# A change to a kernel

A Trainium2 kernel in Tile. Each change is traced through the code before it is run; then its result is given, and at the end why.

## The inputs

From the reference program:

~~~python
D_MODEL = 1024
BATCH = 1
SEQ = 256
DEPTH = 2
M_HEADS = 4
M_HEAD_DIM = 256
M_WIDTH = M_HEADS * M_HEAD_DIM
M_CHUNK = 128
CONV_WIDTH = 5
ATT_SLOTS = 8
ATT_HEAD_DIM = 64
ATT_PATTERNS = ((128, 1), (512, 4), (2048, 16))
N_PATTERNS = 3
ATT_HEADS = ATT_SLOTS * N_PATTERNS
ATT_WIDTH = ATT_HEADS * ATT_HEAD_DIM
ATT_OUT = ATT_SLOTS * ATT_HEAD_DIM
D_FF = -(-8 * D_MODEL // (3 * 256)) * 256
DN_ALPHA = (2 * DEPTH) ** 0.25
DN_BETA = (8 * DEPTH) ** -0.25
LN_EPS = 1e-5
NEG = -1e30
IN_SECTIONS = (2 * M_WIDTH, M_WIDTH, M_WIDTH, 4 * M_HEADS, 3 * ATT_WIDTH, 2 * D_MODEL)
N_IN = sum(IN_SECTIONS)
SSM_HEAD_DIM = 64
SSM_HEADS = D_MODEL // SSM_HEAD_DIM
SSM_WIDTH = SSM_HEADS * SSM_HEAD_DIM
SSM_GROUPS = 2
SSM_STATE = 128
SSM_CONV = 7
SSM_CHUNK = 128
ATTN_HEAD_DIM = 64
ATTN_HEADS = D_MODEL // ATTN_HEAD_DIM
ATTN_KV_HEADS = ATTN_HEADS // 4
ATTN_WIDTH = ATTN_HEADS * ATTN_HEAD_DIM
KV_WIDTH = ATTN_KV_HEADS * ATTN_HEAD_DIM
WINDOW = 128
ATTN_BLOCK = 128
def setup_inputs(seed=0):
    out = dict(first_inputs(seed))
    for name, value in second_inputs(seed + 1).items():
        if name != "x":
            out[name + "_2"] = value
    return out
def setup_inputs(seed=0):
    import zlib
    import numpy as np
    out = dict(_drawn_inputs(seed))
    spreads = {}
    factors = {'conv_w': 3.649,
     'conv_b': 64.0,
     'gn_w': 32.603,
     'b_ada': 3.549,
     'conv_b_2': 3.745,
     'attn_sink_2': 8.0,
     'ffn_conv_b_2': 8.0}
    for name, (base, spread) in spreads.items():
        noise = np.random.default_rng([zlib.crc32(name.encode()), seed]).standard_normal(out[name].shape)
        drawn = base * np.exp(spread * noise) if base else spread * noise
        out[name] = __import__('jax').numpy.asarray(drawn.astype(out[name].dtype))
    for name, factor in factors.items():
        out[name] = (out[name] * factor).astype(out[name].dtype)
    return out
~~~

## The kernel

This version passes the check below. Parts that the changes do not touch are left out, as marked.

~~~python
from contextlib import ExitStack
import numpy as np
import concourse.bass as bass
import concourse.tile as tile
from concourse import mybir
from concourse._compat import with_exitstack
F32 = mybir.dt.float32
F32R = mybir.dt.float32r
AF = mybir.ActivationFunctionType
ALU = mybir.AluOpType
AX = mybir.AxisListType
P = 128
T = 256
D = 1024
DFF = 2816
NF = DFF // P
DEPTH = 2
ALPHA = (2 * DEPTH) ** 0.25
LN_EPS = 1e-5
RMS_EPS = 1e-6
NEG = -1e30
PATTERNS = ((128, 1), (512, 4), (2048, 16))
LOOKAHEAD = 2
SHARED1 = {512: 3, 1024: 5, 2048: 14, 4096: 6}
SHARED2 = {512: 3, 1024: 4, 2048: 14, 3072: 6, 4096: 2}
C_ID, C_TU, C_TL, C_MK = 0, 128, 256, 384
N_CST = 384 + 512
SEC = {"sh1": 0, "sc1": 1, "g1": 2, "sh2": 3, "sc2": 4, "g2": 5}
def gqa_heads():
    order = []
    for base in (0, 8):
        for i in range(4):
            order += [base + i, base + 4 + i]
    return order
# ... lines 35 to 50 left out
def ffn1_chunks(l):
    out = [("w13", l, f) for f in range(NF)]
    out += [("w2", l, c) for c in range(11)]
    return out
def mixer2_chunks(l):
    out = [("z", l, 0, kh) for kh in range(2)]
    out += [("x", l, 4), ("x", l, 5), ("x", l, 0), ("k2", l), ("q2", l, 0), ("v2", l), ("x", l, 1), ("q2", l, 1),
           ("x", l, 2), ("q2", l, 2), ("x", l, 3), ("q2", l, 3)]
    out += [("z", l, 1, kh) for kh in range(2)]
    out += [("w_o2", l, c) for c in range(8)]
    return out
def ffn2_chunks(l):
    out = [("up", l, f) for f in range(NF)]
    out += [("down", l, c) for c in range(11)]
    return out
def ada_chunks(l, names):
    return [("ada", l, SEC[n], q) for n in names for q in range(4)]
def spread(main, extra, first, last):
    out = list(main[:first])
    n, m, done = last - first, len(extra), 0
    for i in range(first, last):
        out.append(main[i])
        while done < m * (i + 1 - first) // n:
            out.append(extra[done])
            done += 1
    return out + list(main[last:])
def make_plan():
    plan = ada_chunks(0, ["sc1", "sh1"])
    for l in range(DEPTH):
        plan += spread(mixer1_chunks(l), ada_chunks(l, ["g1", "sc2", "sh2"]), 20, 46)
        nxt = ada_chunks(l + 1, ["sc1", "sh1"]) if l + 1 < DEPTH else []
        plan += spread(ffn1_chunks(l), ada_chunks(l, ["g2"]) + nxt, 2, 26)
    for l in range(DEPTH):
        plan += mixer2_chunks(l) + ffn2_chunks(l)
    return plan
def w2_units(c):
    units = [(kt, hf) for hf in range(2) for kt in range(NF)]
    return units[4 * c:4 * c + 4]
def wo2_units(c):
    units = [(kt, hf) for kt in range(8, 16) for hf in range(2)]
    units += [(kt, hf) for hf in range(2) for kt in range(8)]
    return units[4 * c:4 * c + 4]
# ... lines 93 to 99 left out
    def pack(mat, kts, cols):
        a = mat.reshape(-1, P, mat.shape[-1])
        return a[kts][:, :, cols].transpose(1, 0, 2).reshape(P, -1)
    def pack2(mat, kts, cols):
        n = len(cols) // 2
        return np.concatenate([pack(mat, kts, cols[:n]), pack(mat, kts, cols[n:])], axis=1)
    def units(mat, us):
        a = mat.reshape(-1, P, 2, 512)
        return np.concatenate([a[kt, :, hf] for kt, hf in us], axis=1)
# ... lines 109 to 162 left out
    def cols(a):
        return a.reshape(DEPTH, -1, P).transpose(0, 2, 1)
    def taps(a):
        return a.reshape(DEPTH, a.shape[1], -1, P).transpose(0, 3, 2, 1).reshape(DEPTH, P, -1)
# ... lines 167 to 175 left out
    tri = np.triu(np.ones((P, P), np.float32))
# ... lines 177 to 182 left out
    for tt in range(2):
# ... lines 184 to 208 left out
def two_blocks_kernel(ctx: ExitStack, tc: tile.TileContext, a: dict, out: bass.AP, stop=None):
    nc = tc.nc
    V, S, G, PE = nc.vector, nc.scalar, nc.gpsimd, nc.tensor
    plan = make_plan()
    cp = ctx.enter_context(tc.tile_pool(name="const", bufs=1))
    wp = ctx.enter_context(tc.tile_pool(name="weights", bufs=2))
    bp = ctx.enter_context(tc.tile_pool(name="big", bufs=8))
    pools = ExitStack()
    cur = {"tp": pools.enter_context(tc.tile_pool(name="tmp1", bufs=2)), "shared": SHARED1}
    lin = ctx.enter_context(tc.tile_pool(name="lin", bufs=4, space=bass.MemoryType.PSUM))
    sm = ctx.enter_context(tc.tile_pool(name="sm", bufs=4, space=bass.MemoryType.PSUM))
    dp = ctx.enter_context(tc.tile_pool(name="dram", bufs=2, space=bass.MemoryType.DRAM))
    def big(name, dt=F32, shape=(P, 8, 256)):
        return bp.tile(list(shape), dt, tag="b8", name=name)
    def tmp(shape, name, dt=F32, bufs=None, parts=P):
        tp, shared = cur["tp"], cur["shared"]
        size = 4 * int(np.prod(shape))
        if size > 256:
            size = next(z for z in shared if z >= size)
            return tp.tile([parts] + list(shape), dt, tag=f"s{size}", name=name, bufs=shared[size])
        return tp.tile([parts] + list(shape), dt, tag=f"t{size}", name=name, bufs=8 if size < 256 else 10)
    def bank(name):
        return sm.tile([P, 512], F32, tag="sm", name=name)
    def lbank(name):
        return lin.tile([P, 512], F32, tag="lin", name=name)
    cst = cp.tile([P, N_CST], F32, name="cst")
    nc.sync.dma_start(cst, a["cst"])
    ident = cst[:, C_ID:C_ID + P]
    triU = cst[:, C_TU:C_TU + P]
    triL = cst[:, C_TL:C_TL + P]
    mk = cst[:, C_MK:C_MK + 512]
    ones = cp.tile([P, P], F32, name="ones")
    V.memset(ones, 1.0)
    mhalf = cp.tile([P, 8], F32, name="mhalf")
    V.memset(mhalf, -0.5)
    x = cp.tile([P, 2, D], F32, name="xres")
    nc.sync.dma_start(x, a["x"])
    cact = cp.tile([P, 8], F32, name="cact")
# ... lines 247 to 250 left out
    for l in range(DEPTH):
        t_ = cp.tile([P, a["pv1"].shape[2]], F32, name=f"pv1_{l}")
        nc.sync.dma_start(t_, a["pv1"][l])
        pv1.append(t_)
    for l in range(DEPTH):
        t_ = cp.tile([P, a["pv2"].shape[2]], F32, name=f"pv2_{l}")
        G.dma_start(t_, a["pv2"][l])
        pv2.append(t_)
        t_ = cp.tile([P, 96], F32, name=f"rw2_{l}")
        G.dma_start(t_, a["rows2"][l:l + 1, :].to_broadcast([P, 96]))
        rw2.append(t_)
    def rowbc(l, off, n, tag, bufs):
        t_ = tmp([n], tag)
        G.dma_start(t_, a["rows1"][l:l + 1, off:off + n].to_broadcast([P, n]))
        return t_
    tc0 = cp.tile([P, 8], F32, name="tc0")
    S.activation(tc0, cact, AF.Tanh, scale=0.5)
    V.scalar_tensor_tensor(tc0, tc0, 1.0, cact, ALU.add, ALU.mult)
    V.tensor_scalar(cact, tc0, 0.5, None, ALU.mult)
    def powm(dst, src, n):
        G.tensor_tensor(out=dst, in0=src, in1=mhalf[:, :n], op=ALU.pow)
    scrt = dp.tile([16, 512], F32, tag="scrt", name="scrt", bufs=1)
    skew = dp.tile([P, 16 * 512], F32, tag="skew", name="skew", bufs=1)
    def rel_table():
        oh = tmp([512], "oh", parts=33)
        rb = tmp([16], "relb", parts=33)
        G.dma_start(oh, a["onehot"])
        G.dma_start(rb, a["relb"])
        ps = bank("rel")
        PE.matmul(ps[0:16, :], rb, oh, start=True, stop=True)
        rt = tmp([512], "rt", parts=16)
        V.tensor_copy(rt, ps[0:16, :])
        G.dma_start(scrt, rt)
        G.dma_start(skew, scrt.rearrange("(o h) x -> o (h x)", o=1).to_broadcast([P, 16 * 512]))
# ... lines 285 to 317 left out
    def emit_load(i):
        d = plan[i]
        raw = wp.tile([P, 2048], F32, tag="raw", name="raw", bufs=3)
# ... lines 321 to 325 left out
        for j in range(2):
            src = raw[:, j * 1024:(j + 1) * 1024]
            hi = wp.tile([P, 1024], F32R, tag="hi", name="hi", bufs=5)
            lo = wp.tile([P, 1024], F32R, tag="lo", name="lo", bufs=5)
# ... lines 330 to 333 left out
    def ensure(n):
        while st["emitted"] < min(n, len(plan)):
            emit_load(st["emitted"])
            st["emitted"] += 1
    deferred = []
    def defer(n, fn):
        deferred.append([n, fn])
    def tick():
        for e in deferred:
            e[0] -= 1
        while True:
            e = next((e for e in deferred if e[0] <= 0), None)
            if e is None:
                break
            deferred.remove(e)
            e[1]()
    def flush():
        while deferred:
            tick()
    def chunk(*d):
        i = st["used"]
        while plan[i][0] == "ada":
            i += 1
        assert plan[i] == d, (plan[i], d)
        st["used"] = i + 1
        ahead, j = 0, i + 1
        while ahead < LOOKAHEAD and j < len(plan):
            ahead += plan[j][0] != "ada"
            j += 1
        ensure(j)
        return ready.pop(i)
    def mm3(outp, sh, sl, mh, ml, first, last):
        PE.matmul(outp, sh, mh, start=first, stop=False)
        PE.matmul(outp, sh, ml, start=False, stop=False)
        PE.matmul(outp, sl, mh, start=False, stop=last)
    def half_views(half, n):
        return tuple(t_.rearrange("p (k n) -> p k n", n=n) for t_ in half)
# ... lines 371 to 386 left out
        def run(k, half, tt):
            hi, lo = half_views(half, 512)
            for i in range(2):
                kt = k + i
                sl = []
                for t_ in u:
                    v = t_[:, kt, :]
                    sl.append(v.rearrange("p (i r) -> p r i", r=2)[:, tt, :] if perm else v[:, tt * P:(tt + 1) * P])
                PE.matmul(outs[tt], sl[0], hi[:, i, :], start=kt == 0, stop=False)
                PE.matmul(outs[tt], sl[0], lo[:, i, :], start=False, stop=False)
                PE.matmul(outs[tt], sl[1], hi[:, i, :], start=False, stop=kt == 7)
        parts = [(k0 + 2 * j, half) for k0, w in ws for j, half in enumerate(w)]
# ... lines 399 to 406 left out
    def lin_units(ws, u, outs, first, last):
        def run(us, half, tt):
            hi, lo = half_views(half, 512)
            for i, (kt, hf) in enumerate(us):
                acth, actl = u(kt)
                o = outs[hf, tt]
                sh, sl = acth[:, tt * P:(tt + 1) * P], actl[:, tt * P:(tt + 1) * P]
                PE.matmul(o, sh, hi[:, i, :], start=kt == first, stop=False)
                PE.matmul(o, sh, lo[:, i, :], start=False, stop=False)
                PE.matmul(o, sl, hi[:, i, :], start=False, stop=kt == last)
        parts = [(us[2 * j:2 * j + 2], half) for w, us in ws for j, half in enumerate(w)]
# ... lines 418 to 421 left out
        else:
            for us, half in parts:
                for tt in range(2):
                    run(us, half, tt)
    def transpose_to(src, dst, scale, bias, tt):
        tk = slice(tt * P, (tt + 1) * P)
        for g in range(2):
# ... lines 429 to 448 left out
    def new_u():
        uh = big("uh", F32R)
        ul = big("ul", F32R)
        return uh, ul
    def norm_stats(tt, hf, stats):
        V.bn_stats(stats[:, tt, hf, :], x[:, tt, hf * 512:(hf + 1) * 512])
    def layer_norm(stats, tt, gr=None, br=None):
        mv = tmp([2], "lnmv")
        rs = tmp([1], "lnrs")
        V.bn_aggr(mv, stats[:, tt, :, :].rearrange("p a b -> p (a b)"))
        V.tensor_scalar(rs, mv[:, 1:2], LN_EPS, None, ALU.add)
        powm(rs, rs, 1)
        if gr is None:
            V.tensor_scalar(x[:, tt, :], x[:, tt, :], mv[:, 0:1], rs, ALU.subtract, ALU.mult)
        else:
            V.scalar_tensor_tensor(x[:, tt, :], x[:, tt, :], mv[:, 0:1], gr, ALU.subtract, ALU.mult)
            V.scalar_tensor_tensor(x[:, tt, :], x[:, tt, :], rs, br, ALU.mult, ALU.add)
    def affine(l, which):
        gr = rowbc(l, 6 * D + which * 2 * D, D, "gb", 1)
        for tt in range(2):
            G.tensor_tensor(out=x[:, tt, :], in0=x[:, tt, :], in1=gr, op=ALU.mult)
        br = rowbc(l, 6 * D + which * 2 * D + D, D, "gb", 1)
        for tt in range(2):
            G.tensor_tensor(out=x[:, tt, :], in0=x[:, tt, :], in1=br, op=ALU.add)
# ... lines 473 to 485 left out
    def norm_u(stats, coef):
        u = new_u()
        with tc.high_priority():
            for tt in range(2):
                layer_norm(stats, tt)
                transpose_to(x[:, tt, :], u, *coef, tt)
        return u
    def log1p_exp_neg(xin, n, tag):
# ... lines 494 to 498 left out
        S.activation(e, e, AF.Exp, scale=-1.0)
# ... lines 500 to 507 left out
        return p
    def small_weights(src, n, tag):
        raw = tmp([8 * n], tag + "r", bufs=1)
        hi = tmp([8 * n], tag + "h", F32R, bufs=1)
        lo = tmp([8 * n], tag + "l", F32R, bufs=1)
        G.dma_start(raw, src)
        S.activation(hi, raw, AF.Copy)
        V.tensor_tensor(lo, raw, hi.bitcast(F32), ALU.subtract)
        return hi.rearrange("p (k n) -> p k n", k=8), lo.rearrange("p (k n) -> p k n", k=8)
    def small_lin(w, u, n):
        hi, lo = w
        zt = bank("smz")
        for kt in range(8):
            mm3(zt[0:n, :T], hi[:, kt, :], lo[:, kt, :], u[0][:, kt, :], u[1][:, kt, :], kt == 0, kt == 7)
        zs_ = tmp([T], "smzs", parts=n)
        V.tensor_copy(zs_, zt[0:n, :T])
        ps = bank("smt")
        for tt in range(2):
            PE.transpose(ps[:, tt * n:(tt + 1) * n], zs_[:, tt * P:(tt + 1) * P], ident[0:n, 0:n])
        return ps
    def conv_silu(ps, nt, cw, cb, ntap, ct0, dst):
        acc = tmp([nt, T], "cacc")
        m = ntap // 2
# ... lines 531 to 543 left out
        S.activation(th, acc, AF.Tanh, scale=0.5)
        V.scalar_tensor_tensor(dst, th, 1.0, acc, ALU.add, ALU.mult)
    def mixer1(l, u):
# ... lines 547 to 566 left out
        def gates_b():
            cu = bank("cum")
            for e, terms in ((0, ((triU, 0),)), (2, ((ones, 0), (triU, 2))), (3, ((triL, 3),)),
                             (1, ((ones, 3), (triL, 1)))):
                for i, (lt, s) in enumerate(terms):
                    PE.matmul(cu[:, 4 * e:4 * e + 4], lt, ls[:, 4 * s:4 * s + 4], start=i == 0,
                              stop=i == len(terms) - 1)
            V.tensor_copy(bcum, cu[:, 0:16])
            V.tensor_tensor(gg.rearrange("p (e h) -> p e h", h=4), z4[:, :, 0, :],
                            bcum.rearrange("p (e h) -> p e h", h=4), ALU.subtract)
        def gates_c():
            tr = bank("gtr")
            for tt in range(2):
                PE.transpose(tr[0:8, tt * P:(tt + 1) * P], gg[:, tt * 8:tt * 8 + 8], ident)
            gr = tmp([T], "gr8", parts=8)
            V.tensor_copy(gr, tr[0:8, :T])
            scr = dp.tile([8, T], F32, tag="scrg", name="scrg")
            G.dma_start(scr, gr)
            G.dma_start(grow, scr.rearrange("(o h) t -> o h t", o=1).to_broadcast([P, 8, T]))
# ... lines 586 to 590 left out
        def att_values(g):
            vb = [lbank("avl"), lbank("avl")]
            for kh in range(2):
                lin_mv([(4 * kh, chunk("a_v", l, g, kh))], u, vb, perm=True)
                tick()
            v = vt[:, g] if g < 2 else vt2
            for tt in range(2):
                S.activation(v[:, tt, :], vb[tt], AF.Copy)
            va.append(v)
# ... lines 600 to 602 left out
        def head(h, qT, kT, v):
            hc = (h % 2) * 256
            s = {}
            def scores():
# ... lines 607 to 611 left out
                E = tmp([2, 2, T], "mE")
# ... lines 613 to 643 left out
            def trans():
                tr = bank("mpt")
                for tt in range(2):
                    for c in range(2):
                        PE.transpose(tr[:, c * T + tt * P:c * T + (tt + 1) * P], s["p"][:, tt, c * P:(c + 1) * P],
                                     ident)
                pt = tmp([2, T], "mPT")
                S.activation(pt, tr.rearrange("p (c t) -> p c t", c=2), AF.Copy)
                s["pt"] = pt
# ... lines 653 to 672 left out
            def fin():
                tr = bank("mht")
                for c in range(2):
                    for tt in range(2):
                        PE.transpose(tr[:, c * T + tt * P:c * T + (tt + 1) * P], s["hg"][:, tt, c * P:(c + 1) * P],
                                     ident)
                for c in range(2):
                    ct = 2 * h + c
                    S.activation(ya[0][:, ct, :], tr[:, c * T:(c + 1) * T], AF.Copy, scale=gnh[:, ct:ct + 1])
                    V.scalar_tensor_tensor(ya[1][:, ct, :], tr[:, c * T:(c + 1) * T], gnh[:, ct:ct + 1],
                                           ya[0][:, ct, :].bitcast(F32), ALU.mult, ALU.subtract)
            for i, fn in enumerate((scores, trans, pv_, fin)):
                defer(1 + i, fn)
        for hp in range(2):
# ... lines 687 to 690 left out
            for tt in range(2):
                S.activation(oth[:, tt, hp * 512:(hp + 1) * 512], ob[tt], AF.Tanh, scale=0.5)
            vb = [lbank("mvl"), lbank("mvl")]
            for kh in range(2):
# ... lines 695 to 697 left out
            for tt in range(2):
                S.activation(v[:, tt, :], vb[tt], AF.Copy)
            for h in (2 * hp, 2 * hp + 1):
                qk = []
                for i, nm in enumerate(("m_q", "m_k")):
                    ps, = lin_st(chunk(nm, l, h), u)
                    t_ = tmp([2, T], nm, bufs=2)
                    conv_silu(ps, 2, conv_w, conv_b, 5, 8 * i + 2 * h, t_)
                    qk.append(t_)
                    tick()
                head(h, qk[0], qk[1], v)
                if h < 3:
                    att_values(h)
        ybt = big("yb", F32R)
        yb = (ybt[:, 0:4], ybt[:, 4:8])
        def slots(j, qk):
# ... lines 714 to 717 left out
            def score(i):
                def run():
                    h0 = 64 * i
                    for tt in range(2):
                        e = 2 * tt + i
                        b_ = tmp([512], "abias")
                        nc.sync.dma_start(b_, a["bt"][2 * j + i][:, tt, :])
                        sp = bank("as")
                        q = [qk[g][h0:h0 + 64, 0, tt * P:(tt + 1) * P] for g in range(3)]
                        PE.matmul(sp[:, 0:T], q[0], qk[0][h0:h0 + 64, 1, :], start=True, stop=True)
                        for g in (1, 2):
                            c0 = 128 + 128 * g
                            PE.matmul(sp[:, c0:c0 + P], q[g], qk[g][h0:h0 + 64, 1, tt * P:(tt + 1) * P],
                                      start=True, stop=True)
                        pt = tmp([512], "aP", bufs=4)
                        V.tensor_tensor_reduce(pt, sp, b_, -1.0, -2 * NEG, ALU.add, ALU.min,
                                               nm[:, e:e + 1])
                        S.activation(pt, pt, AF.Exp, scale=-1.0, bias=nm[:, e:e + 1], accum_out=sums[:, e:e + 1])
                        s[i, tt] = pt
                return run
            def trans():
                V.reciprocal(r, sums)
                for i in range(2):
                    for tt in range(2):
# ... lines 742 to 745 left out
                        if tt:
                            S.activation(pt, tr, AF.Copy)
                        else:
                            V.tensor_copy(pt, tr)
                        s["t", i, tt] = pt
            def pv_():
# ... lines 752 to 761 left out
                V.tensor_tensor(os_, o[:, 0:256].rearrange("p (e d) -> p e d", d=64),
                                r.rearrange("p (e o) -> p e o", o=1).to_broadcast([P, 4, 64]), ALU.mult)
                s["o"] = os_.rearrange("p e d -> p (e d)")
            def fin():
                tr = bank("aot")
                for tt in range(2):
                    PE.transpose(tr[:, tt * P:(tt + 1) * P], s["o"][:, tt * P:(tt + 1) * P], ident)
                src = tr[:, 0:T].rearrange("p (r i) -> p r i", r=2)
                dh = yb[0][:, j, :].rearrange("p (i r) -> p r i", r=2)
                dl = yb[1][:, j, :].rearrange("p (i r) -> p r i", r=2)
                S.activation(dh, src, AF.Copy)
                V.tensor_tensor(dl, src, dh.bitcast(F32), ALU.subtract)
            for n_, fn in ((1, score(0)), (2, score(1)), (3, trans), (4, pv_), (5, fin)):
                defer(n_, fn)
        for j in range(4):
            qk = [tmp([2, T], "aqk") for _ in range(3)]
            for g in range(3):
                ps, = lin_st(chunk("a_qk", l, j, g), u)
                src = ps.rearrange("p (c i r) -> p c r i", c=2, r=2)
                dst = qk[g].rearrange("p c (r i) -> p c r i", r=2)
                S.activation(dst[:, 0], src[:, 0], AF.Copy, scale=0.125)
                V.tensor_copy(dst[:, 1], src[:, 1])
                tick()
            slots(j, qk)
        gab = []
        for c in range(8):
            if c % 4 == 0:
                gab.append(big("gab", shape=(P, 4, 2, T)))
            ps, = lin_st(chunk("gab", l, c), u)
            S.activation(gab[c // 4][:, c % 4].rearrange("p x t -> p (x t)"), ps, AF.Tanh, scale=0.5)
            tick()
        flush()
        for c in range(2):
            for i, ps in enumerate(lin_st(chunk("w_b", l, c), yb, nk=4)):
                gb = gab[c][:, 2 * i:2 * i + 2, 1, :]
                V.scalar_tensor_tensor(gb, gb, 1.0, ps.rearrange("p (c t) -> p c t", c=2), ALU.add, ALU.mult)
        m = new_u()
        for c in range(4):
# ... lines 800 to 804 left out
            mh, ml = (t_[:, 2 * c:2 * c + 2, :] for t_ in m)
            S.activation(mh, ga, AF.Copy)
            V.tensor_tensor(ml, ga, mh.bitcast(F32), ALU.subtract)
        stats = tmp([2, 2, 6], "lnst")
# ... lines 809 to 814 left out
    def residual(yo, hf, gr, stats):
        c = slice(hf * 512, (hf + 1) * 512)
        with tc.high_priority():
            for tt in range(2):
                t_ = tmp([512], "rest")
                V.scalar_tensor_tensor(t_, yo[tt], 0.5, gr[:, c], ALU.mult, ALU.mult)
                V.scalar_tensor_tensor(x[:, tt, c], x[:, tt, c], ALPHA, t_, ALU.mult, ALU.add)
                norm_stats(tt, hf, stats)
    def ff_tiles():
        hs = [big("ffh", F32R) for _ in range(3)]
        ls_ = [big("ffl", F32R) for _ in range(3)]
        return lambda kt: (hs[kt // 8][:, kt % 8, :], ls_[kt // 8][:, kt % 8, :])
    def ffn_in(kind, l, u, tail):
        for f in range(NF):
            tail(f, lin_st(chunk(kind, l, f), u)[0])
    def ffn_out(kind, l, act, done):
        outs = {(hf, tt): lbank("ffo") for hf in range(2) for tt in range(2)}
        for c in range(9):
            lin_units([(chunk(kind, l, c), w2_units(c))], act, outs, 0, NF - 1)
            if c == 5:
                done(0, [outs[0, 0], outs[0, 1]])
        lin_units([(chunk(kind, l, c), w2_units(c)) for c in (9, 10)], act, outs, 0, NF - 1)
        done(1, [outs[1, 0], outs[1, 1]])
    def ffn1(l, u):
        act = ff_tiles()
        def tail(f, ps):
            th = tmp([T], "fth")
            S.activation(th, ps[:, :T], AF.Tanh, scale=0.5)
            V.scalar_tensor_tensor(th, th, 1.0, ps[:, :T], ALU.add, ALU.mult)
            gt = tmp([T], "fgt")
            V.tensor_tensor(gt, th, ps[:, T:], ALU.mult)
            fh, fl = act(f)
            S.activation(fh, gt, AF.Copy)
            V.tensor_tensor(fl, gt, fh.bitcast(F32), ALU.subtract)
        ffn_in("w13", l, u, tail)
# ... lines 850 to 853 left out
    for tt in range(2):
# ... lines 855 to 876 left out
        for tt in range(2):
# ... lines 878 to 882 left out
    cur["tp"] = ctx.enter_context(tc.tile_pool(name="tmp2", bufs=2, reuse_waits="tile"))
    cur["shared"] = SHARED2
    def rms_sum(tt, hf, ss):
        j = tmp([512], "rsq")
        S.activation(j, x[:, tt, hf * 512:(hf + 1) * 512], AF.Square, accum_out=ss[:, tt, hf:hf + 1])
    def rms_rstd(ss, tt):
        rs = tmp([1], "rrs")
        V.tensor_tensor(rs, ss[:, tt, 0:1], ss[:, tt, 1:2], ALU.add)
        V.tensor_scalar(rs, rs, 1.0 / D, RMS_EPS, ALU.mult, ALU.add)
        powm(rs, rs, 1)
        return rs
    def rms_u(ss, w):
        xn = big("xn", shape=(P, 2, D))
        u = new_u()
        with tc.high_priority():
            for tt in range(2):
                rs = rms_rstd(ss, tt)
                V.tensor_scalar(xn[:, tt, :], x[:, tt, :], rs, None, ALU.mult)
                transpose_to(xn[:, tt, :], u, w, None, tt)
        return u
    def mixer2(l, u):
        pv, rw = pv2[l], rw2[l]
        conv_w, conv_b = pv[:, 24:108], pv[:, 108:120]
        snh = tmp([8], "snh")
        V.tensor_scalar(snh, pv[:, 16:24], 0.5, None, ALU.mult)
        dtb, alog, dsk, sink = rw[:, 0:32], rw[:, 32:64], rw[:, 64:80], rw[:, 80:96]
        nsink = tmp([16], "nsink")
        V.tensor_scalar(nsink, sink, -1.0, None, ALU.mult)
        wd = small_weights(a["wdt"][l], 32, "wd")
        dps = small_lin(wd, u, 32)
        dr = tmp([2, 32], "dtr")
        V.tensor_tensor(dr, dps[:, 0:64].rearrange("p (t n) -> p t n", t=2),
                        dtb.rearrange("p (o n) -> p o n", o=1).to_broadcast([P, 2, 32]), ALU.add)
        drf = dr.rearrange("p t n -> p (t n)")
        lp = log1p_exp_neg(drf, 64, "ld")
        dt = tmp([2, 32], "dt")
        dtf = dt.rearrange("p t n -> p (t n)")
        V.scalar_tensor_tensor(dtf, drf, 0.0, lp, ALU.max, ALU.add)
        ea = tmp([32], "ea")
        S.activation(ea, alog, AF.Exp)
        adt = tmp([2, 32], "adt")
        V.scalar_tensor_tensor(adt, dt, -1.0, ea.rearrange("p (o n) -> p o n", o=1).to_broadcast([P, 2, 32]),
                               ALU.mult, ALU.mult)
        ac = tmp([2, 32], "ac")
        nac = tmp([2, 32], "nac")
        scr = dp.tile([32, T], F32, tag="scra", name="scra")
        def acum():
            cu = bank("acu")
            for tt, d, terms in ((0, 0, ((triU, 0),)), (1, 0, ((ones, 0), (triU, 1))), (1, 1, ((triL, 1),)),
                                 (0, 1, ((ones, 1), (triL, 0)))):
                o = cu[:, tt * 32 + d * 16:tt * 32 + d * 16 + 16]
                for i, (lt, s) in enumerate(terms):
                    PE.matmul(o, lt, adt[:, s, d * 16:d * 16 + 16], start=i == 0, stop=i == len(terms) - 1)
            cv = cu[:, 0:64].rearrange("p (t n) -> p t n", t=2)
            V.tensor_copy(ac, cv)
            V.tensor_scalar(nac, cv, -1.0, None, ALU.mult)
        def arows():
            tr = bank("atr")
            for tt in range(2):
                PE.transpose(tr[0:32, tt * P:(tt + 1) * P], ac[:, tt, :], ident)
            ar = tmp([T], "ar32", parts=32)
            V.tensor_copy(ar, tr[0:32, :T])
            G.dma_start(scr, ar)
        xs = big("xs", shape=(P, 2, D))
        ysb = big("ysb", shape=(P, 2, D))
        zs = big("zs", shape=(P, 2, D))
        bc = {}
        cb = {}
        mixs = []
        mixa = (big("mixah", F32R), big("mixal", F32R))
        def cb_prep(g):
            def run():
                ps = bank("cb")
                for s in range(2):
                    PE.matmul(ps[:, s * T:(s + 1) * T], bc[4][:, g, s * P:(s + 1) * P], bc[5][:, g, :],
                              start=True, stop=True)
                t_ = tmp([2, 384], "cbt", bufs=2)
                def masked(dst, src, tri):
                    V.scalar_tensor_tensor(dst, src, 0.25, tri, ALU.mult, ALU.mult)
                masked(t_[:, 0, 0:128], ps[:, 0:128], triU)
                S.activation(t_[:, 0, 128:256], ps[:, 128:256], AF.Copy, scale=0.25)
                masked(t_[:, 0, 256:384], ps[:, 384:512], triU)
                S.activation(t_[:, 1, 0:128], ps[:, 256:384], AF.Copy, scale=0.25)
                masked(t_[:, 1, 128:256], ps[:, 384:512], triL)
                masked(t_[:, 1, 256:384], ps[:, 0:128], triL)
                cb[g] = t_
            return run
        def xs_trans(i, xt):
            def run():
                tr = bank("xst")
                for tt in range(2):
                    for c in range(2):
                        PE.transpose(tr[:, tt * T + c * P:tt * T + (c + 1) * P], xt[:, c, tt * P:(tt + 1) * P], ident)
                cs = slice(i * 256, (i + 1) * 256)
                S.activation(xs[:, :, cs], tr.rearrange("p (t c) -> p t c", t=2), AF.Copy, scale=0.5)
            return run
        rows = scr.rearrange("(d h) t -> d h t", d=2)
        def ssd_quarter(i):
            s = {}
            def mats(h):
                def run():
                    hh = h % 2
                    if hh == 0:
                        rt = tmp([2, 2, T], "arow")
                        for d in range(2):
                            G.dma_start(rt[:, d], rows[d:d + 1, h:h + 2, :].to_broadcast([P, 2, T]))
                        s["rt"] = rt
                    rt = s["rt"]
                    g = h // 8
                    dd = tmp([2, 384], "sD")
                    V.tensor_scalar(dd[:, 0, 0:256], rt[:, 0, hh, :], nac[:, 0, h:h + 1], 0.0, ALU.add, ALU.min)
                    V.tensor_scalar(dd[:, 0, 256:384], rt[:, 0, hh, P:], nac[:, 1, h:h + 1], 0.0, ALU.add, ALU.min)
                    V.tensor_scalar(dd[:, 1, 0:256], rt[:, 1, hh, :], nac[:, 1, 16 + h:17 + h], 0.0, ALU.add, ALU.min)
                    V.tensor_scalar(dd[:, 1, 256:384], rt[:, 1, hh, :P], nac[:, 0, 16 + h:17 + h], 0.0, ALU.add,
                                    ALU.min)
                    S.activation(dd, dd, AF.Exp)
                    m = tmp([2, T], "sM", bufs=3)
                    t_ = tmp([2, P], "sT")
                    c = cb[g]
                    V.scalar_tensor_tensor(m[:, 0, :], dd[:, 0, 0:256], dt[:, 0, h:h + 1], c[:, 0, 0:256],
                                           ALU.mult, ALU.mult)
                    V.scalar_tensor_tensor(m[:, 1, :], dd[:, 1, 0:256], dt[:, 1, 16 + h:17 + h], c[:, 1, 0:256],
                                           ALU.mult, ALU.mult)
                    V.scalar_tensor_tensor(t_[:, 0, :], dd[:, 1, 256:384], dt[:, 0, 16 + h:17 + h], c[:, 1, 256:384],
                                           ALU.mult, ALU.mult)
                    V.scalar_tensor_tensor(t_[:, 1, :], dd[:, 0, 256:384], dt[:, 1, h:h + 1], c[:, 0, 256:384],
                                           ALU.mult, ALU.mult)
                    V.tensor_tensor(m[:, 0, :P], m[:, 0, :P], t_[:, 0, :], ALU.add)
                    V.tensor_tensor(m[:, 1, P:], m[:, 1, P:], t_[:, 1, :], ALU.add)
                    s[h] = m
                return run
            def prod(h):
                def run():
                    if h % 4 == 0:
                        s["y"] = bank("sy")
                    m = s.pop(h)
                    for tt in range(2):
                        o = s["y"][:, tt * T + (h % 4) * 64:tt * T + (h % 4) * 64 + 64]
                        for c in range(2):
                            PE.matmul(o, m[:, c, tt * P:(tt + 1) * P], xs[:, c, h * 64:(h + 1) * 64],
                                      start=c == 0, stop=c == 1)
                    if h % 4 == 3:
                        cs = slice(i * 256, (i + 1) * 256)
                        for tt in range(2):
                            V.tensor_tensor(ysb[:, tt, cs].rearrange("p (h d) -> p h d", d=64),
                                            xs[:, tt, cs].rearrange("p (h d) -> p h d", d=64),
                                            dsk[:, 4 * i:4 * i + 4].rearrange("p (h o) -> p h o", o=1)
                                            .to_broadcast([P, 4, 64]), ALU.mult)
                        V.tensor_tensor(ysb[:, :, cs], ysb[:, :, cs], s["y"].rearrange("p (t c) -> p t c", t=2),
                                        ALU.add)
                return run
            fns = [mats(4 * i)]
            for h in range(4 * i, 4 * i + 4):
                if h < 4 * i + 3:
                    fns.append(mats(h + 1))
                fns.append(prod(h))
            return fns
        def group_norm(g):
            def run():
                cs = slice(g * 512, (g + 1) * 512)
                ss = tmp([2], "gss")
                for tt in range(2):
                    V.tensor_tensor(ysb[:, tt, cs], ysb[:, tt, cs], zs[:, tt, cs], ALU.mult)
                    j = tmp([512], "rest")
                    S.activation(j, ysb[:, tt, cs], AF.Square, accum_out=ss[:, tt:tt + 1])
                V.tensor_scalar(ss, ss, 0.25 / 512, RMS_EPS, ALU.mult, ALU.add)
                powm(ss, ss, 2)
                for tt in range(2):
                    V.tensor_scalar(ysb[:, tt, cs], ysb[:, tt, cs], ss[:, tt:tt + 1], None, ALU.mult)
            return run
        def group_trans(g):
            def run():
                for ct in range(4 * g, 4 * g + 4):
                    ps = bank("gtr2")
                    for tt in range(2):
                        PE.transpose(ps[:, tt * P:(tt + 1) * P], ysb[:, tt, ct * P:(ct + 1) * P], ident)
                    hi, lo = (t_[:, ct, :] for t_ in mixs)
                    S.activation(hi, ps[:, :T], AF.Copy, scale=snh[:, ct:ct + 1])
                    V.scalar_tensor_tensor(lo, ps[:, :T], snh[:, ct:ct + 1], hi.bitcast(F32), ALU.mult, ALU.subtract)
            return run
        kk = tmp([2, T], "m_q")
        vv = tmp([2, 256], "m_k")
        qts = {}
        def attn(c):
            s = {}
            wts = {}
            def load(i):
                def run():
                    wts[i] = tmp([2, 384], "wtab")
                    src = bass.AP(tensor=skew.tensor, offset=skew.offset + (4 * c + 2 * i) * 512 + 127,
                                  ap=[[16 * 512 - 1, P], [512, 2], [1, 384]])
                    nc.sync.dma_start(wts[i], src)
                return run
            nm = tmp([8], "qnm")
# ... lines 1077 to 1079 left out
            def score(i):
                def run():
                    hd = 4 * c + i
                    h0 = 64 * (i % 2)
                    kt = c // 2
                    sp = bank("qs")
                    pt = tmp([2, T], "qP", bufs=4)
                    for tt in range(2):
                        PE.matmul(sp[:, tt * T:(tt + 1) * T], qt[h0:h0 + 64, i // 2, tt * P:(tt + 1) * P],
                                  kk[h0:h0 + 64, kt, :], start=True, stop=True)
                    for tt in range(2):
                        e = 2 * i + tt
                        w0 = 128 - 128 * tt
                        V.tensor_tensor_reduce(pt[:, tt, :], sp[:, tt * T:(tt + 1) * T], wts[i // 2][:, i % 2, w0:w0 + 256], -1.0,
                                               nsink[:, hd:hd + 1], ALU.add, ALU.min, nm[:, e:e + 1])
                        S.activation(pt[:, tt, :], pt[:, tt, :], AF.Exp, scale=-1.0, bias=nm[:, e:e + 1],
                                     accum_out=sums[:, e:e + 1])
                    s[i] = pt
                return run
            def trans(i):
                def run():
                    tr = bank("qtr")
                    for tt in range(2):
                        for k in range(2):
                            PE.transpose(tr[:, k * T + tt * P:k * T + (tt + 1) * P], s[i][:, tt, k * P:(k + 1) * P],
                                         ident)
                    pt = tmp([2, T], "qPT", bufs=4)
                    if i % 2:
                        S.activation(pt, tr.rearrange("p (k t) -> p k t", k=2), AF.Copy)
                    else:
                        V.tensor_copy(pt, tr.rearrange("p (k t) -> p k t", k=2))
                    s["t", i] = pt
                return run
            def pv_():
# ... lines 1114 to 1121 left out
                V.tensor_tensor(es, nm.rearrange("p (i t) -> p i t", t=2),
                                sink[:, 4 * c:4 * c + 4].rearrange("p (i o) -> p i o", o=1).to_broadcast([P, 4, 2]),
                                ALU.add)
                S.activation(es, es, AF.Exp)
                V.tensor_tensor(r, es.rearrange("p i t -> p (i t)"), sums, ALU.add)
                V.reciprocal(r, r)
                os_ = tmp([2, 4, 64], "qos")
                for tt in range(2):
                    V.tensor_tensor(os_[:, tt], o[:, tt * 256:(tt + 1) * 256].rearrange("p (i d) -> p i d", d=64),
                                    r.rearrange("p (i t) -> p t i", t=2)[:, tt, :].rearrange("p (i o) -> p i o", o=1)
                                    .to_broadcast([P, 4, 64]), ALU.mult)
                s["o"] = os_
            def fin():
                tr = bank("qot")
                for i in range(2):
                    for tt in range(2):
                        PE.transpose(tr[:, i * T + tt * P:i * T + (tt + 1) * P],
                                     s["o"][:, tt, 2 * i:2 * i + 2, :].rearrange("p i d -> p (i d)"), ident)
                src = tr.rearrange("p (i t) -> p i t", i=2)
                hi, lo = (t_[:, 2 * c:2 * c + 2, :] for t_ in mixa)
                S.activation(hi, src, AF.Copy)
                V.tensor_tensor(lo, src, hi.bitcast(F32), ALU.subtract)
            return [load(0), score(0), load(1), score(1), trans(0), score(2), trans(1), score(3), trans(2), trans(3), pv_, fin]
        xbc = {}
        def x_tail(i, ps):
            xt = tmp([2, T], "xbc" if i < 4 else f"xbc{i}")
            conv_silu(ps, 2, conv_w, conv_b, 7, 2 * i, xt)
            if i >= 4:
                bc[i] = xt
            else:
                queue.insert(0, xs_trans(i, xt))
                queue.extend(ssd_quarter(i))
        def q_tail(c, ps):
            qt = tmp([2, T], "q2t")
            S.activation(qt, ps.rearrange("p (c t) -> p c t", c=2), AF.Copy, scale=0.125)
            qts[c] = qt
        queue = []
        aqueue = []
        def pump(n, m=0):
            for _ in range(n):
                if queue:
                    queue.pop(0)()
            for _ in range(m):
                if aqueue:
                    aqueue.pop(0)()
        def do_z(hf):
            zb = [lbank("zl"), lbank("zl")]
            if hf == 0:
                lin_mv([(4 * kh, chunk("z", l, hf, kh)) for kh in range(2)], u, zb)
            else:
                for kh in range(2):
                    lin_mv([(4 * kh, chunk("z", l, hf, kh))], u, zb)
                    pump(2, 4)
            for tt in range(2):
                t_ = tmp([512], "rest")
                S.activation(t_, zb[tt], AF.Tanh, scale=0.5)
                V.scalar_tensor_tensor(zs[:, tt, hf * 512:(hf + 1) * 512], t_, 1.0, zb[tt], ALU.add, ALU.mult)
        def st(kind, *d):
            return lin_st(chunk(kind, l, *d), u)[0]
# ... lines 1181 to 1186 left out
        ps = st("x", 0)
# ... lines 1188 to 1190 left out
        ps = st("k2")
        S.activation(kk, ps.rearrange("p (c t) -> p c t", c=2), AF.Copy)
        pump(3)
        q_tail(0, st("q2", 0))
# ... lines 1195 to 1197 left out
        for tt in range(2):
            o = vb[:, tt * 256:(tt + 1) * 256]
            for j, half in enumerate(w):
                hi, lo = half_views(half, 256)
                for i in range(4):
# ... lines 1203 to 1206 left out
                    PE.matmul(o, sl, hi[:, i, :], start=False, stop=kt == 7)
        S.activation(vv, vb.rearrange("p (t c) -> p t c", t=2), AF.Copy)
        aqueue.extend(attn(0))
        pump(2, 4)
# ... lines 1211 to 1216 left out
        do_z(1)
        mixs += [big("mixsh", F32R), big("mixsl", F32R)]
        pump(0, len(aqueue))
        outs = {(hf, tt): lbank("wo2") for hf in range(2) for tt in range(2)}
        act = lambda kt: tuple(t_[:, kt % 8, :] for t_ in (mixs if kt < 8 else mixa))
        group_norm(0)()
        group_trans(0)()
        for c in range(4):
            lin_units([(chunk("w_o2", l, c), wo2_units(c))], act, outs, 8, 7)
            pump(-(-len(queue) // (4 - c)))
        group_norm(1)()
        group_trans(1)()
        ss = tmp([2, 2], "rss")
        def add(hf):
            with tc.high_priority():
                for tt in range(2):
                    xc = x[:, tt, hf * 512:(hf + 1) * 512]
                    V.tensor_tensor(xc, xc, outs[hf, tt], ALU.add)
                    rms_sum(tt, hf, ss)
# ... lines 1236 to 1241 left out
    def ffn2(l, u):
# ... lines 1243 to 1245 left out
        def tail(f, ps):
            acc = tmp([T], "fgt")
            g0 = ps[:, :T]
            S.activation(acc, g0, AF.Identity, scale=cw[:, 3 * f + 1:3 * f + 2], bias=cb_[:, f:f + 1])
            V.scalar_tensor_tensor(acc[:, 1:], g0[:, :T - 1], cw[:, 3 * f:3 * f + 1], acc[:, 1:], ALU.mult, ALU.add)
            V.scalar_tensor_tensor(acc[:, :T - 1], g0[:, 1:], cw[:, 3 * f + 2:3 * f + 3], acc[:, :T - 1],
                                   ALU.mult, ALU.add)
            th = tmp([T], "fth")
            S.activation(th, acc, AF.Tanh, scale=0.5)
            V.scalar_tensor_tensor(th, th, 1.0, acc, ALU.add, ALU.mult)
            gt = tmp([T], "fgu")
            V.tensor_tensor(gt, th, ps[:, T:], ALU.mult)
            fh, fl = act(f)
            S.activation(fh, gt, AF.Copy)
            V.tensor_tensor(fl, gt, fh.bitcast(F32), ALU.subtract)
        ffn_in("up", l, u, tail)
        ss = tmp([2, 2], "rss")
        def done(hf, yo):
            with tc.high_priority():
                for tt in range(2):
                    xc = x[:, tt, hf * 512:(hf + 1) * 512]
                    V.scalar_tensor_tensor(xc, yo[tt], 0.5, xc, ALU.mult, ALU.add)
                    rms_sum(tt, hf, ss)
# ... lines 1269 to 1271 left out
    for tt in range(2):
# ... lines 1273 to 1284 left out
    for tt in range(2):
        V.scalar_tensor_tensor(x[:, tt, :], x[:, tt, :], rms_rstd(ss, tt), fw, ALU.mult, ALU.mult)
        nc.sync.dma_start(out[tt * P:(tt + 1) * P, :], x[:, tt, :])
def kernel(**inputs):
# ... lines 1289 to 1293 left out
    for name, arr in host.items():
        arrays[f"in_{name}_dram"] = arr
        aps[name] = nc.dram_tensor(f"in_{name}_dram", arr.shape, mybir.dt.from_np(arr.dtype),
                                   kind="ExternalInput").ap()
    o = nc.dram_tensor("out_0_dram", (T, D), F32, kind="ExternalOutput").ap()
# ... lines 1299 to 1303 left out
~~~

## The check

Each version is built for the chip and then run in the instruction-level simulator with its race detector on. The run must end, and the outputs must be finite and agree with the reference within bounds. A version can fail by a data race, a semaphore race, a deadlock, NaN or inf, wrong values, a read of memory that it has not written, or a refusal by the build. The simulator fills memory that was never written with NaN and refuses most reads of bytes that still belong to an earlier tile. Tile gives a tile its slot at its first write; tiles of one tag take their slots in the order in which the code first writes them, while other ready work may be reordered; a deadlock over slots is found when the kernel is built.

## Change 1, to the kernel above

~~~diff
--- before.py
+++ after.py
@@ -943,7 +943,6 @@
             ar = tmp([T], "ar32", parts=32)
             V.tensor_copy(ar, tr[0:32, :T])
             G.dma_start(scr, ar)
-        xs = big("xs", shape=(P, 2, D))
         ysb = big("ysb", shape=(P, 2, D))
         zs = big("zs", shape=(P, 2, D))
         bc = {}
@@ -973,9 +972,24 @@
                 for tt in range(2):
                     for c in range(2):
                         PE.transpose(tr[:, tt * T + c * P:tt * T + (c + 1) * P], xt[:, c, tt * P:(tt + 1) * P], ident)
-                cs = slice(i * 256, (i + 1) * 256)
-                S.activation(xs[:, :, cs], tr.rearrange("p (t c) -> p t c", t=2), AF.Copy, scale=0.5)
+                xq = tmp([2, 256], "xq")
+                S.activation(xq, tr.rearrange("p (t c) -> p t c", t=2), AF.Copy, scale=0.5)
+                if i % 2 == 0:
+                    xds[i // 2] = big("xd", shape=(P, 2, 2, 2, 256))
+                xd = xds[i // 2][:, i % 2]
+                for d in range(2):
+                    for tt in range(2):
+                        w_ = dt[:, tt, 16 * d + 4 * i:16 * d + 4 * i + 4].rearrange("p (h o) -> p h o", o=1)
+                        V.tensor_tensor(xd[:, d, tt].rearrange("p (h d) -> p h d", d=64),
+                                        xq[:, tt].rearrange("p (h d) -> p h d", d=64), w_.to_broadcast([P, 4, 64]),
+                                        ALU.mult)
+                for tt in range(2):
+                    G.tensor_tensor(out=ysb[:, tt, i * 256:(i + 1) * 256].rearrange("p (h d) -> p h d", d=64),
+                                    in0=xq[:, tt].rearrange("p (h d) -> p h d", d=64),
+                                    in1=dsk[:, 4 * i:4 * i + 4].rearrange("p (h o) -> p h o", o=1)
+                                    .to_broadcast([P, 4, 64]), op=ALU.mult)
             return run
+        xds = {}
         rows = scr.rearrange("(d h) t -> d h t", d=2)
         def ssd_quarter(i):
             s = {}
@@ -989,45 +1003,34 @@
                         s["rt"] = rt
                     rt = s["rt"]
                     g = h // 8
-                    dd = tmp([2, 384], "sD")
-                    V.tensor_scalar(dd[:, 0, 0:256], rt[:, 0, hh, :], nac[:, 0, h:h + 1], 0.0, ALU.add, ALU.min)
-                    V.tensor_scalar(dd[:, 0, 256:384], rt[:, 0, hh, P:], nac[:, 1, h:h + 1], 0.0, ALU.add, ALU.min)
-                    V.tensor_scalar(dd[:, 1, 0:256], rt[:, 1, hh, :], nac[:, 1, 16 + h:17 + h], 0.0, ALU.add, ALU.min)
-                    V.tensor_scalar(dd[:, 1, 256:384], rt[:, 1, hh, :P], nac[:, 0, 16 + h:17 + h], 0.0, ALU.add,
-                                    ALU.min)
-                    S.activation(dd, dd, AF.Exp)
-                    m = tmp([2, T], "sM", bufs=3)
-                    t_ = tmp([2, P], "sT")
-                    c = cb[g]
-                    V.scalar_tensor_tensor(m[:, 0, :], dd[:, 0, 0:256], dt[:, 0, h:h + 1], c[:, 0, 0:256],
-                                           ALU.mult, ALU.mult)
-                    V.scalar_tensor_tensor(m[:, 1, :], dd[:, 1, 0:256], dt[:, 1, 16 + h:17 + h], c[:, 1, 0:256],
-                                           ALU.mult, ALU.mult)
-                    V.scalar_tensor_tensor(t_[:, 0, :], dd[:, 1, 256:384], dt[:, 0, 16 + h:17 + h], c[:, 1, 256:384],
-                                           ALU.mult, ALU.mult)
-                    V.scalar_tensor_tensor(t_[:, 1, :], dd[:, 0, 256:384], dt[:, 1, h:h + 1], c[:, 0, 256:384],
-                                           ALU.mult, ALU.mult)
-                    V.tensor_tensor(m[:, 0, :P], m[:, 0, :P], t_[:, 0, :], ALU.add)
-                    V.tensor_tensor(m[:, 1, P:], m[:, 1, P:], t_[:, 1, :], ALU.add)
+                    m = tmp([2, 384], "sM")
+                    for d, o, n, src in ((0, 0, 256, 0), (0, 256, 128, 1), (1, 0, 256, 1), (1, 256, 128, 0)):
+                        t0 = 0 if n == 256 else 128 * (1 - d)
+                        S.activation(m[:, d, o:o + n], rt[:, d, hh, t0:t0 + n], AF.Exp,
+                                     bias=nac[:, src, 16 * d + h:16 * d + h + 1])
+                    V.scalar_tensor_tensor(m, m, 1.0, cb[g], ALU.min, ALU.mult)
                     s[h] = m
                 return run
             def prod(h):
                 def run():
                     if h % 4 == 0:
                         s["y"] = bank("sy")
-                    m = s.pop(h)
+                    m, xd = s.pop(h), xds[i // 2][:, i % 2]
                     for tt in range(2):
                         o = s["y"][:, tt * T + (h % 4) * 64:tt * T + (h % 4) * 64 + 64]
-                        for c in range(2):
-                            PE.matmul(o, m[:, c, tt * P:(tt + 1) * P], xs[:, c, h * 64:(h + 1) * 64],
-                                      start=c == 0, stop=c == 1)
+                        parts = []
+                        for d in range(2):
+                            for c in range(2):
+                                if d == 0 and c > tt or d == 1 and c < tt:
+                                    continue
+                                whole = c == d
+                                l0 = tt * P if whole else 256
+                                parts.append((m[:, d, l0:l0 + P], xd[:, d, c]))
+                        for k, (lt, xv) in enumerate(parts):
+                            PE.matmul(o, lt, xv[:, (h % 4) * 64:(h % 4) * 64 + 64], start=k == 0,
+                                      stop=k == len(parts) - 1)
                     if h % 4 == 3:
                         cs = slice(i * 256, (i + 1) * 256)
-                        for tt in range(2):
-                            V.tensor_tensor(ysb[:, tt, cs].rearrange("p (h d) -> p h d", d=64),
-                                            xs[:, tt, cs].rearrange("p (h d) -> p h d", d=64),
-                                            dsk[:, 4 * i:4 * i + 4].rearrange("p (h o) -> p h o", o=1)
-                                            .to_broadcast([P, 4, 64]), ALU.mult)
                         V.tensor_tensor(ysb[:, :, cs], ysb[:, :, cs], s["y"].rearrange("p (t c) -> p t c", t=2),
                                         ALU.add)
                 return run
~~~

### Trace

1. The diff in order.
   - `xs`, a `b8` tile, is removed.
   - `xs_trans` now evacuates into `xq` (tag `s2048`). It scales that by `dt` into `xd` (a `b8` tile per pair of quarters) and writes `ysb` with the `dsk` product on GpSimd.
   - `xds = {}` is added.
   - In `mats`, `sD` (`s3072`), the old `sM` (`s2048`) and `sT` (`s1024`) give way to one `sM` of [2,384] (`s3072`). It is filled by four Exp activations with a pointer bias, followed by one min/mult.
   - `prod` issues three matmuls per token tile instead of two.
   - The `dsk` product is removed from the end of `prod`.

2. Are the shapes legal?
   - `xd` has shape (P,2,2,2,256): 2048 elements, 8 KiB, the same as (P,8,256).
   - `xds[i // 2][:, i % 2]` is [P,2,2,256], and `xd[:, d, tt]` is [P,256], viewed as 4×64.
   - `w_` is `dt[:, tt, 16d+4i : +4]` broadcast to [P,4,64]. For i=3, d=1 it covers columns 28 to 31 of 32, so it stays in bounds.
   - The GpSimd product reads `xq` and `dsk` and writes `ysb`, all in SBUF. The Trainium skill bars GpSimd from PSUM, and no PSUM operand is present. Legal.

3. Does each name exist, with its bytes written, before the first read?
   - `dt` is computed before the closures are made.
   - `xds` is assigned before any `x_tail` call.
   - The plan order is x4, x5, x0, then x1, x2, x3. `x_tail` inserts `xs_trans(i)` at the front of the queue and appends `ssd_quarter(i)` at the back, so quarter i's `prod` follows its own transposition.
   - `xs_trans(1)` and `xs_trans(3)` use a tile created by their even partner. That needs 0 before 1 and 2 before 3. Some pumps between these chunks are left out. The printed order puts a `q2` chunk between every two of them, and nothing printed reverses it.
   - Both halves of `xd` that a quarter reads are written by that quarter's own four multiplies.

4. Do the exponent windows match the removed ones?
   - (0,0,256,0): row d=0, t 0 to 255, bias `nac[:,0,h]`. The old line was the same.
   - (0,256,128,1): t0 = 128, bias `nac[:,1,h]`. The old slice was `P:`.
   - (1,0,256,1): t0 = 0, bias `nac[:,1,16+h]`. Same.
   - (1,256,128,0): t0 = 128*(1-1) = 0, bias `nac[:,0,16+h]`. The old slice was `:P`.
   - exp is monotonic, so min(exp(v),1) equals exp(min(v,0)). All 768 elements of `m` are written before the min. Equal in value.

5. Does `cb[g]` line up with `m`? The table holds, for d=0, (s0,t0) with triU, (s0,t1) and (s1,t1) with triU. For d=1 it holds (s1,t0), (s1,t1) with triL and (s0,t0) with triL. These are exactly the source and target tiles of step 4.

6. The `prod` loop by hand.
   - tt=0, d=0: c=0 is whole, l0=0, block (s0,t0); c=1 is skipped.
   - tt=0, d=1: c=0 takes l0=256, block (s0,t0) with triL; c=1 is whole, l0=0, block (s1,t0).
   - tt=1, d=0: c=0 is whole, l0=128, block (s0,t1); c=1 takes l0=256, block (s1,t1).
   - tt=1, d=1: c=0 is skipped; c=1 is whole, l0=128, block (s1,t1) with triL.
   - Each uses `xd[:, d, c]`, scaled by the source token's `dt` in direction d. The old code put that factor, `dt[:, c, 16d+h]`, on the same blocks. The slice `(h % 4) * 64` stays inside the quarter's 256 columns. The arithmetic is unchanged.

7. Could PSUM groups in bank `sy` disturb one another? Each group has three matmuls on 64 columns, with `start` only at k=0. The Trainium skill's PSUM page says a first matmul clears the written-bits of the bank but not its data, which harms only a group still open. Each group's three matmuls are issued in a row before the next `start`, and matmuls run in program order. Closed.

8. Can the `b8` tag (8 slots) deadlock?
   - Before x2, live: u 2, `ysb`, `zs`, `mixa` 2, `xds[0]`: 7.
   - With `xds[1]`: 8. `xn` had its last read in the transposes that make u.
   - `mixs` needs two more. Its first write is in `group_trans(0)`, after `do_z(1)`, the last printed user of u. Two slots come free and `xds[0]` has had its last reader in `prod`, so live is `ysb`, `zs`, `mixa` 2, `xds[1]`, `mixs` 2 = 7.
   - The following tiles come after the `w_o2` stage, when `xd` and `ysb` are finished. It fits exactly.

9. Can `s3072` (6 slots) deadlock? The `bufs` argument is ignored above 256 bytes.
   - Users are `cbt` 2, `wtab` and `sM`.
   - `load(1)` comes while `wts[0]` still serves `score(1)`: two `wtab`. The next attention group's `load(0)` follows `score(3)` in the queue, so never three.
   - `mats(h+1)` precedes `prod(h)`: two `sM`. A new quarter starts after the previous last `prod`.
   - Peak: 2+2+2 = 6, including the tile being allocated. First writes go in code order, so each request finds a slot whose readers all come earlier. No cycle.

10. `s2048` (14 slots) loses up to two long-lived `sM` tiles and gains one `xq`, whose readers all sit in the same closure. While `xs_trans` runs, `xq` takes one slot where pending `sM` tiles held one or two once quarters were running. At x0, before any `sM`, the printed holders are few: `kk`, `xbc4`, `xbc5`, `xt` and conv temporaries. No shortage follows.

11. Is the new GpSimd write of `ysb` ordered with VectorE? `ysb[:, tt, 256i:…]` is written by GpSimd and later read and written by the add in `prod`. The tile's access history gives the dependency and its semaphore. GpSimd reads `xq` behind the ScalarE write by the same means. `group_norm(g)` still follows the adds of its two quarters as before.

12. Can exp without the earlier clamp give inf? Above the diagonal v = ac[t]-ac[s] is positive, up to the sum of 127 steps of dt·exp(alog). A sum above about 88 overflows fp32 to inf. `min` with 1.0 then gives 1, and the mask gives 0, so no NaN arises because the clamp precedes the zero mask. Whether a transient inf is reached depends on dt bias and `alog` magnitudes that are not printed. A finite rt and finite nac exclude inf minus inf. This stays a possible fault only.

13. Forecast: indices, slots and ordering close. The riskiest new access is the unclamped Exp into `m`, closed for the outputs by `V.scalar_tensor_tensor(m, m, 1.0, cb[g], ALU.min, ALU.mult)`. An intermediate inf is the remaining way to fail. A pass is the likelier result.

Verdict before the run: it passes the check (chance of passing: 70 in 100).

### Result

The version produced NaN or inf.

~~~text
NonfiniteError: dt.float32@arow_12214_set+256:[[1024, 128], [1, 256]]_acted has 4270 nonfinite elements, 13.031005859375%
~~~

## Trying a fix

Step 12 names this fault. `arow…+256` over `[1, 256]` is `rt[:, 0, 1, 0:256]`, the first window of an odd `h`; 4270 of 32768 Exp outputs are nonfinite. The check refuses the intermediate itself, so the sum must be clamped at 0 before `Exp`.

~~~diff
--- before.py
+++ after.py
@@ -1007,7 +1007,8 @@
                     for d, o, n, src in ((0, 0, 256, 0), (0, 256, 128, 1), (1, 0, 256, 1), (1, 256, 128, 0)):
                         t0 = 0 if n == 256 else 128 * (1 - d)
-                        S.activation(m[:, d, o:o + n], rt[:, d, hh, t0:t0 + n], AF.Exp,
-                                     bias=nac[:, src, 16 * d + h:16 * d + h + 1])
-                    V.scalar_tensor_tensor(m, m, 1.0, cb[g], ALU.min, ALU.mult)
+                        V.tensor_scalar(m[:, d, o:o + n], rt[:, d, hh, t0:t0 + n],
+                                        nac[:, src, 16 * d + h:16 * d + h + 1], 0.0, ALU.add, ALU.min)
+                    S.activation(m, m, AF.Exp)
+                    V.tensor_tensor(m, m, cb[g], ALU.mult)
                     s[h] = m
                 return run
~~~

Each exponent is at most 0, so every Exp result lies between 0 and 1 and the table product stays finite. The four windows fill all 768 elements of `m` before the Exp reads them. No tile or slot is added, and the `dt` folding, `xd` and three matmuls remain. The chief remaining risk is a fault later in the run, in the GpSimd product or the new `xd` path, that the refusal hid; steps 6 and 11 argue against it. Chance of passing: 90 in 100.

The patched version passed the check.

The run confirms that clamping each sum at 0 before `Exp` cures the fault, with no tile and no manual dependency added; it was not run on a chip. All four windows are mended, and each holds a masked diagonal triangle. The patch gives up the pointer-bias Exps and the fused `ALU.min`: VectorE has five instructions per head in `mats`, against one in change 1 and ten before it. The `xd` folding stays. That all four clamps are needed was not tested singly.

## Why change 1 failed

The deciding rule comes from the check, which lists NaN or inf among the faults, and from the message, which names the result of an activation and not an output of the kernel: a nonfinite result of an activation fails, even where it is only an intermediate. Before the change, the four `V.tensor_scalar` lines protected this Exp: their `0.0, ALU.add, ALU.min` bounded every exponent, masked elements included, while the changed code applied `ALU.min` only to the result.

On a chip, not run, the code's `min` would turn +inf into 1 and the zero mask of `cb` would make it 0. The output would likely be finite, so only the checker objects.

The trace in hindsight. Step 12 reached the exact arithmetic: "A sum above about 88 overflows fp32 to inf". It then left this as "a possible fault only" because the magnitudes were not printed, and step 13 named an intermediate inf as "the remaining way to fail" but still forecast a pass. The check also covers intermediate values, so closing the outputs did not close this fault.

The input magnitudes were indeed unprinted, but the loss of the guard in all four removed `V.tensor_scalar` lines should have ranked first.

Step 12's "Above the diagonal" is loose about the place: in `m` the source s is the partition and the target t runs along the row, so for d = 0, the direction of the window that failed, the positive sums lie at t < s, below the diagonal, and only for d = 1 above it.

Step 4's "Equal in value" is true of the value after the minimum, since min(inf, 1) is 1. It says nothing of the intermediate, where exp(v) can be inf before the `min`. The patched version keeps the block indices, the tiles and the GpSimd product that the other steps examined, and it passed.

To carry over. When a change moves a clamp from before an Exp to after it, bound the exponent over every element computed, masked ones included. If the check inspects intermediates, a finite final output does not close the question.
